# A change to a kernel

A Trainium2 kernel in raw Bass. Each change is traced through the code before it is run; then its result is given, and at the end why.

## The inputs

From the reference program:

~~~python
D_MODEL = 2048
BATCH = 1
SEQ = 256
DEPTH = 1
N_MEM = 256
BRANCH_W = 1024
N_BRANCH = 3
CHUNK = 128
SG_GROUPS = 8
SG_GROUP_W = BRANCH_W // SG_GROUPS
SSM_GROUP_W = 16
SSM_GROUPS = BRANCH_W // SSM_GROUP_W
SSM_STATE = 64
XA_HEADS = 4
XA_HEAD_DIM = BRANCH_W // XA_HEADS
N_IN = 7 * BRANCH_W + N_BRANCH * D_MODEL
EPS = 1e-6
DT_MIN = 1e-3
DT_MAX = 1e-1
EIG_CLIP = 1e-4
N_MIXERS = 2
GRID_W = 64
N_HEADS = 16
HEAD_DIM = D_MODEL // N_HEADS
WIN_H_MAX = 8
WIN_W = 16
CONV_WIDTH = 31
D_FF = 4 * D_MODEL
N_CONV_LAYERS = (DEPTH + N_MIXERS - 1) // N_MIXERS
N_NA_LAYERS = DEPTH // N_MIXERS
NORM_EPS = 1e-5
_drawn_inputs = setup_inputs
def setup_inputs(seed=0):
    out = dict(first_inputs(seed))
    for name, value in second_inputs(seed + 1).items():
        if name != "x":
            out[name + "_2"] = value
    return out
def setup_inputs(seed=0):
    import zlib
    import numpy as np
    out = dict(_drawn_inputs(seed))
    spreads = {}
    factors = {'mem_norm_g': 8.0,
     'sg_ln_g': 18.998,
     'sg_ln_b': 64.0,
     'ssm_a_re': 64.0,
     'ssm_a_im': 27.88,
     'ssm_log_dt': 28.112,
     'ssm_b_re': 38.296,
     'ssm_b_im': 38.296,
     'ssm_c_re': 37.992,
     'ssm_c_im': 38.536,
     'glu_w': 16.614,
     'glu_b': 64.0,
     'norm_mix_g_2': 6.061,
     'norm_ffn_g_2': 3.997,
     'final_norm_g_2': 7.809,
     'conv_b_pw1_2': 6.134,
     'conv_b_dw_2': 10.161,
     'conv_ln_g_2': 5.571,
     'conv_ln_b_2': 6.591,
     'conv_b_pw2_2': 4.078,
     'sg_b': 3.342}
    for name, (base, spread) in spreads.items():
        noise = np.random.default_rng([zlib.crc32(name.encode()), seed]).standard_normal(out[name].shape)
        drawn = base * np.exp(spread * noise) if base else spread * noise
        out[name] = __import__('jax').numpy.asarray(drawn.astype(out[name].dtype))
    for name, factor in factors.items():
        out[name] = (out[name] * factor).astype(out[name].dtype)
    return out
~~~

## The kernel

This version passes the check below. Parts that the changes do not touch are left out, as marked.

~~~python
import math
from contextlib import ExitStack
import numpy as np
import concourse.bass as bass
from concourse import mybir
F32 = mybir.dt.float32
F32R = mybir.dt.float32r
I32 = mybir.dt.int32
ALU = mybir.AluOpType
ACT = mybir.ActivationFunctionType
AX = mybir.AxisListType.X
T = 256
RAW, WN = 7, 4
CH = 1024
MAGIC = 12582912.0
C_OFF = {}
_n = 0
# ... lines 18 to 20 left out
    C_OFF[_name] = (_n, _w)
    _n += _w
NCONST = _n
class Job:
    def __init__(self, stage, t, kind, name, idx, nch):
        self.stage, self.t, self.kind, self.name, self.idx, self.nch = stage, t, kind, name, idx, nch
        self.banks, self.before, self.members = [], [], ()
# ... lines 28 to 33 stand in the diff
    held = [None] * 4
    b = 0
    def group(*members):
        nonlocal b
        for j in members:
            nb = 3 if j.stage in NEAR_S5 else 4
            for _ in range(2 if j.kind == "M" else 1):
                j.banks.append(b % nb)
                j.before.append(held[b % nb])
                held[b % nb] = j
                b = b % nb + 1
            if j.kind == "W":
                counts["comb"] += 1
                j.comb = counts["comb"]
                if j.stage not in ("p2", "dn"):
                    counts["half"] += 1
                    j.half = counts["half"]
            else:
                counts["evac"] += len(j.banks)
                j.evac = counts["evac"]
            jobs.append(j)
        for i in range(members[0].nch):
            for j in members:
                steps.append((j, i))
                j.end = len(steps)
# ... lines 59 to 86 left out
    def one(stage, t, kind, name, idx, nch):
        group(Job(stage, t, kind, name, idx, nch))
# ... lines 89 to 124 left out
    for t in range(2, 16):
        one("a", t, "T", "w_p1", t, 2)
        one("gt", t, "T", "w_p1", 16 + t, 2)
        for i, at in enumerate((6, 9, 12, 15, 15, 15)):
            if t == at:
                one("cv", ON_PE[i], "C", "w_cv", i, 1)
# ... lines 131 to 143 stand in the diff
STEP, JOBS = plan()
NC = len(STEP)
# ... lines 146 to 149 left out
AT = {(j.stage, j.t): j for j in JOBS}
def end(stage, t):
    return AT[stage, t].end
# ... lines 153 to 158 stand in the diff
ON_POOL = set(range(P1 + 3, P1_END + 12)) - set(range(P1_END, P1_END + 3)) - PLAIN
LOW_V, LOW_G, HIGH = {}, {}, {}
for _c in range(NC):
    HIGH[_c] = HIGH.get(_c - 1, 0) + (_c not in PLAIN)
# ... lines 163 to 172 left out
LN_V, Z, Z_STEP = 48, 55, 4
# ... lines 174 to 178 left out
    def wait_ge(self, sem, v):
        if self.seen.get(id(sem), 0) < v:
            self.e.wait_ge(sem, v)
            self.seen[id(sem)] = v
    def own(self):
        self.n += 1
        return 1
class HiLo:
    def __init__(self, both, n):
        self.hi, self.lo = both[:, 0:n, :], both[:, n:2 * n, :]
        self.both = both.rearrange("p (h n) t -> p h n t", h=2)
def taps_plan():
    lanes, nxt, done, have, at, n_done = {}, 0, set(), 0, {}, 0
# ... lines 192 to 227 left out
OUT, FFN = first("out"), first("up")
# ... lines 229 to 231 left out
POST = end("out", 15)
HIGH_POST = range(POST + 3, POST + 11)
LN2 = P1_END
LAST_PAD = end("gt", 15)
HIGH_LN = range(LN2 + 4, LN2 + 10)
# ... lines 237 to 239 left out
def _build(nc, a, out, ctx):
    def sem(name):
        return ctx.enter_context(nc.semaphore(name))
    ctx.enter_context(nc.sbuf_tensor("arena", [128, 212800 // 4], F32))
    base = 16512
    def at(name, off, n, dt=F32):
        return nc.alloc_sbuf_tensor_at(name, [128, n], dt, offset=base + off)[:, :]
    K1 = 1024
    o_raw, o_wh = 0, RAW * 4 * K1
    o_H = (RAW + WN) * 4 * K1
    o_YA = o_H + 32 * K1
    o_YX = o_YA + 16 * K1
    o_YB = o_YX + 16 * K1
    o_X = o_YB + 16 * K1
    o_M = o_X + 16 * K1
    o_F = o_M + 16 * K1
    o_C = o_F + 40 * K1
    raw = at("raw", o_raw, RAW * CH).rearrange("p (s n) -> p s n", s=RAW)
    wl = at("wl", o_raw, RAW * CH, F32R).rearrange("p (s n) -> p s n", s=RAW)
    wh = at("wh", o_wh, WN * CH, F32R).rearrange("p (s n) -> p s n", s=WN)
# ... lines 260 to 264 left out
    Yr = tiles("Yr", o_YA, 48, F32R)
    Xf = tiles("Xf", o_X, 16)
    Mf = tiles("Mf", o_M, 16)
    cst = at("cst", o_C, NCONST)
    o = o_C + NCONST * 4
    ones = at("ones", o, 128)
# ... lines 271 to 298 left out
    KT = tiles("KT", o_X + 8 * K1, 8)
# ... lines 300 to 305 left out
    fold = [tiles(f"fold{i}", o_F + (8 + 4 * i) * K1, 4) for i in range(2)]
# ... lines 307 to 314 stand in the diff
    dg = at("dg", o_F + 35 * K1, 512).rearrange("p (n t) -> p n t", n=4)
    unit = at("unit", o_F + 37 * K1, 128)
    bank = [ctx.enter_context(nc.psum_tensor(f"bank{i}", [128, 512], F32))[:, :] for i in range(8)]
# ... lines 318 to 324 left out
    mgp = HiLo(Yr[:, 0:32, :], 16)
# ... lines 326 to 332 stand in the diff
    r_mem, r_x = Pb
    st = small[:, 32:64]
    rs_x, rs_mem = st[:, 0:2], st[:, 2:4]
# ... lines 336 to 341 stand in the diff
    def cvs(name):
# ... lines 343 to 347 left out
        return by_cos[i], by_sin[i]
# ... lines 349 to 359 stand in the diff
    s_sum, s_mean, s_eps, s_root, s_rstd = sem("s_sum"), sem("s_mean"), sem("s_eps"), sem("s_root"), sem("s_rstd")
    s_xdg, s_rb = sem("s_xdg"), sem("s_rb")
    s_ones, s_id = sem("s_ones"), sem("s_id")
# ... lines 363 to 378 left out
    s_sc, s_max, s_exp, s_soft, s_tr, s_pt, s_pv, s_o = (sem("s_sc"), sem("s_max"), sem("s_exp"), sem("s_soft"),
                                                         sem("s_tr"), sem("s_pt"), sem("s_pv"), sem("s_o"))
# ... lines 381 to 388 left out
    s_piv, s_mA, s_ctr, s_lsq, s_lnm = sem("s_piv"), sem("s_mA"), sem("s_ctr"), sem("s_lsq"), sem("s_lnm")
    s_lneps, s_lnroot, s_lns, s_lsil, s_cph, s_cpl = (sem("s_lneps"), sem("s_lnroot"), sem("s_lns"), sem("s_lsil"),
# ... lines 391 to 410 stand in the diff
        w.wait_ge(s_conv, sum(t <= max(ts) for t in ON_DVE))
        for t in ON_PE:
            if t in ts:
                w.wait_ge(s_evac, AT["cv", t].evac)
    def sync(e):
# ... lines 416 to 422 stand in the diff
            e.dma_start(a["padded"][i, :, :], wide[i]).then_inc(s_away, 16)
# ... lines 424 to 442 left out
        for c in range(1, NC + 1):
            if c == LAST_PAD - 2:
                shift(14)
# ... lines 446 to 452 stand in the diff
            if j is not None and j.t in ON_PE and j.t < 14:
# ... lines 454 to 464 left out
                e.dma_start(sgb[:, :, :], a["sgb"]).then_inc(s_sg, 16)
# ... lines 466 to 475 stand in the diff
        w.wait_ge(s_fin_a, 1)
        e.dma_start(out[:, 0, 0:1024], xt[:, 0, 0:1024]).then_inc(s_out, 16)
# ... lines 478 to 485 left out
    def gpsimd(e):
        w = Waits(e)
        def low(c):
            if c not in ON_POOL:
                return
            w.wait_ge(s_hi, HIGH[c])
            if c >= P1 + 3:
# ... lines 493 to 500 stand in the diff
            d, p = (x.rearrange("p r (a b) -> p r a b", a=16) for x in (cs, wpt))
# ... lines 502 to 512 left out
            e.tensor_tensor(p[:, 1, :, :], *sides(1, 1), ALU.mult).then_inc(s_p, w.own())
# ... lines 514 to 519 stand in the diff
                        channel_multiplier=1).then_inc(s_id, 1)
        for c in range(1, NC):
# ... lines 522 to 534 left out
            if c == S5:
# ... lines 536 to 550 stand in the diff
        def norm_across(n, dst):
            w.wait_ge(s_rb, n)
            e.activation(dst, bank[7][:, 0:T], ACT.Copy, scale=2048.0).then_inc(s_rstd, 1)
# ... lines 554 to 559 stand in the diff
# ... lines 560 to 562 left out
        def evac(j):
# ... lines 564 to 677 left out
            elif j.stage == "p2":
# ... lines 679 to 681 left out
                e.activation(h2.hi[:, t, :], Xf[:, t, :], ACT.Copy, scale=cv("ffn", t)).then_inc(s_h2h, 1)
                if t >= 8:
# ... lines 684 to 701 stand in the diff
# ... lines 702 to 814 left out
        for c in range(1, NC + 1):
            if c in (1, 2):
                for i in (2 * c - 2, 2 * c - 1):
                    e.activation(sq0[:, 4 * i:4 * i + 4, :], Xf[:, 4 * i:4 * i + 4, :], ACT.Square).then_inc(s_xq, 1)
# ... lines 819 to 826 stand in the diff
# ... lines 827 to 870 left out
            if ended(c - 1, "out") and c <= POST:
# ... lines 872 to 878 stand in the diff
            if c == POST:
# ... lines 880 to 882 left out
            if c == PIVOT:
                w.wait_ge(s_piv, 1)
                e.activation(mA, bank[7][:, 0:T], ACT.Copy, scale=4.0).then_inc(s_mA, 1)
            if c == LN2 - 1:
# ... lines 887 to 894 stand in the diff
                e.activation(xt[:, n % 2, n // 2 * 512:n // 2 * 512 + 512], bank[4 + n % 3], ACT.Copy).then_inc(s_xt, 1)
# ... lines 896 to 900 left out
    def vector(e):
        w = Waits(e)
        def low(c):
# ... lines 904 to 911 stand in the diff
# ... lines 912 to 919 left out
        def norm_rows(n, v):
            w.wait_ge(s_mean, n)
            e.tensor_scalar(v, bank[7][:, 0:2], 1e-6, None, ALU.add).then_inc(s_eps, 1)
            w.wait_ge(s_root, n)
            e.reciprocal(v, v).then_inc(s_v, w.own())
# ... lines 925 to 935 stand in the diff
# ... lines 936 to 949 left out
        def gated(j, n, other, pair, scale=None):
# ... lines 951 to 955 left out
            if scale is None:
                e.tensor_tensor(pair.lo[:, j.t, :], s, pair.hi[:, j.t, :].bitcast(F32), ALU.subtract).then_inc(s_gl, 1)
# ... lines 958 to 963 stand in the diff
# ... lines 964 to 1021 left out
                taps(("before", j.end))
# ... lines 1023 to 1053 left out
            elif j.stage == "p2":
# ... lines 1055 to 1066 left out
                else:
                    w.wait_ge(s_fqs, t)
                    e.tensor_tensor(keep[0], keep[0], scrB[t % 8], ALU.add).then_inc(s_fqs, 1)
            elif j.stage == "up":
# ... lines 1071 to 1091 stand in the diff
                        x = xt[:, h, g * 512:g * 512 + 512]
# ... lines 1093 to 1334 left out
        def out_first(t):
            w.wait_ge(s_psq, t + 1)
            if t == 0:
                e.tensor_scalar(keep[0], scrB[2], 1.0, None, ALU.mult).then_inc(s_psum, 1)
            else:
# ... lines 1340 to 1346 stand in the diff
            e.tensor_tensor(scrB[6], Xf[:, t, :], F0[:, t, :], ALU.mult).then_inc(s_v, w.own())
# ... lines 1348 to 1361 left out
        def post(c):
            j = AT["out", 15]
            p, ff, xf, xx = (bank[7][:, 2 * i:2 * i + 2] for i in range(4))
# ... lines 1365 to 1371 stand in the diff
            w.wait_ge(s_mean, 4)
            e.tensor_scalar(r, p, 1e-6, None, ALU.add).then_inc(s_eps, 1)
# ... lines 1374 to 1500 left out
        for i in range(4):
# ... lines 1502 to 1505 left out
            for c in ((0,), (1, 2), (3,), ())[i]:
                low(c)
# ... lines 1508 to 1515 stand in the diff
                evac(j)
# ... lines 1517 to 1576 left out
                e.tensor_scalar(cvs("wdw"), cvs("wdw"), 0.5, None, ALU.mult).then_inc(s_wdw, 1)
# ... lines 1578 to 1593 left out
# ... lines 1594 to 1606 stand in the diff
            x = xt[:, h, 1536:2048]
            e.scalar_tensor_tensor(x, x, rows_r[:, h:h + 1], finB[:, 1536:2048], ALU.mult, ALU.mult).then_inc(s_fin, 1)
# ... lines 1609 to 1612 left out
    def tensor(e):
        w = Waits(e)
        ACTS = {"bx": (hp0, s_x0l, 1, 0), "q": (hp0, s_x0l, 1, 0), "av": (hp, s_hl, 2, 0), "k": (mp, s_ml, 2, 0),
                "v": (mp, s_ml, 2, 0), "au": (hp, s_hl, 2, 0), "ag": (hp, s_hl, 2, 0), "g0": (hp, s_hl, 2, 0),
                "b0": (ya, s_gl, 1, 0), "xg": (hp, s_hl, 2, 0), "g2": (hp, s_hl, 2, 0), "b2": (yx, s_gl, 1, 8),
# ... lines 1618 to 1624 stand in the diff
            else:
                w.wait_ge(s_low_v, LOW_V[c])
        def ready(per, k):
            return k // per + 1 if per else NORMED_FOR[k]
# ... lines 1629 to 1645 stand in the diff
            if j.kind == "G":
                ins = chunk_for_all(j, i, s, r, pair, s_act, per)
            elif j.kind == "M":
# ... lines 1649 to 1659 stand in the diff
                        ins = e.matmul(dst, xl, rh, start=False, stop=last_part and kk == 1)
            elif j.kind == "W":
                dst = bank[j.banks[0]]
                w.wait_ge(s_hi, HIGH[c])
# ... lines 1664 to 1686 stand in the diff
            for kk in range(lead.kpc):
                k = lead.kpc * i + kk
                w.wait_ge(s_act, ready(per, k))
                for m, j in enumerate(lead.members):
                    if k == 0:
                        for before in j.before:
                            if before is not None and before.kind == "W":
                                w.wait_ge(s_comb, before.comb)
# ... lines 1695 to 1701 stand in the diff
                        e.matmul(both.rearrange("p (h t) -> p h t", h=2), lh, pair.both[:, :, k, :], start=a, stop=z,
# ... lines 1703 to 1713 left out
        def stats(src, col, first_part=False):
            for h in range(2):
# ... lines 1716 to 1724 stand in the diff
            w.wait_ge(s_rstd, n - 1)
# ... lines 1726 to 1754 left out
        def softmax(c):
# ... lines 1756 to 1774 left out
            elif i >= 10:
# ... lines 1776 to 1779 left out
                for m in range(2):
                    ins = e.matmul(bank[7][:, 0:T], Vn[:, m, n * 128:n * 128 + 128], pT[:, m, :], start=m == 0,
# ... lines 1782 to 1793 stand in the diff
# ... lines 1794 to 1816 left out
        for c in range(NC):
# ... lines 1818 to 1878 left out
            if c == LN2:
# ... lines 1880 to 1886 stand in the diff
# ... lines 1887 to 1910 left out
def kernel(**x):
# ... lines 1912 to 1920 left out
    def tilesM(w):
        k, n = w.shape
        return np.ascontiguousarray(w.reshape(k // 256, 2, 128, n // 512, 512).transpose(3, 0, 2, 1, 4)
                                    .reshape(n // 512, k // 256, 128, 1024))
# ... lines 1925 to 1929 left out
    wdw = x["conv_w_dw_2"][0].reshape(31, 16, 128).transpose(2, 1, 0).reshape(128, 496)
# ... lines 1931 to 1938 left out
    cst = np.ascontiguousarray(np.concatenate([parts[k] for k in C_OFF], axis=1))
# ... lines 1940 to 1954 left out
# ... lines 1955 to 1960 stand in the diff
        "xT": actT(x["x"]), "memT": actT(x["mem"]), "cst": cst, "BT": BT, "CT": CT,
# ... lines 1962 to 1968 left out
# ... lines 1969 to 1975 stand in the diff
# ... lines 1976 to 1983 left out
~~~

## The check

Each version is built for the chip and then run in the instruction-level simulator with its race detector on. The run must end, and the outputs must be finite and agree with the reference within bounds. A version can fail by a data race, a semaphore race, a deadlock, NaN or inf, wrong values, a read of memory that it has not written, or a refusal by the build. The simulator fills memory that was never written with NaN and refuses most reads of bytes that still belong to an earlier tile.

## Change 1, to the kernel above

~~~diff
--- before.py
+++ after.py
@@ -28,6 +28,12 @@
         self.end = self.half = self.comb = self.evac = self.col = self.grp = 0
         self.tells = False
 NEAR_S5 = ("au", "ag", "g0", "b0", "xg", "g2", "b2", "g1", "glu")
+PARTS = ("a", "b", "v1", "d", "v2", "c", "v4")
+BLOCKS = {"a": 0, "b": 1, "c": 2, "d": 3}
+LEFT = {"a": 1, "b": 3, "v1": 4, "d": 6, "v2": 5, "c": 0, "v4": 2}
+MADE = {"v1": 1, "b": 2, "v2": 3, "v4": 4}
+FREED = {"a": 1, "b": 3, "d": 4, "v2": 5, "v1": 7, "c": 8, "v4": 9}
+QUADS, UP_ALONE, PAIRS = 24, 11, 10
 def plan():
     steps, jobs = [], []
     counts = {"half": 0, "comb": 0, "evac": 0, "grp": 0}
@@ -131,13 +137,34 @@
     together("p2g", "w_p2g", [Job("p2", t, "W", "w_p2", 0, 8) for t in range(4)], 1, 2)
     for t in range(4, 16):
         one("p2", t, "W", "w_p2", t, 2)
-    for q in range(4):
-        if q == 0:
-            group(*[Job("up", t, "W", "w_up", t, 2) for t in range(4)])
-        for t in range(0 if q else 4, 16):
-            one("up", 16 * q + t, "W", "w_up", 16 * q + t, 2)
-        for g in range(4):
-            one("dn", 4 * q + g, "M", "w_dn", 4 * q + g, 8)
+    group(*[Job("up", t, "W", "w_up", t, 2) for t in range(4)])
+    for t in range(4, UP_ALONE):
+        one("up", t, "W", "w_up", t, 2)
+    in_turn = None
+    for m in range(QUADS):
+        for half in (PARTS[0:4], PARTS[4:7]):
+            for part in half:
+                j = Job("dq", (m, part), "S", "w_dq", m, 1)
+                j.banks = [PARTS.index(part)]
+                steps.append((j, BLOCKS.get(part)))
+                j.end = len(steps)
+                jobs.append(j)
+            t = UP_ALONE + 2 * m + (half[0] != "a")
+            u = Job("up", t, "W", "w_up", t, 2)
+            u.banks, u.before = [7], [in_turn]
+            in_turn = u
+            counts["comb"] += 1
+            counts["half"] += 1
+            u.comb, u.half = counts["comb"], counts["half"]
+            jobs.append(u)
+            for i in range(2):
+                steps.append((u, i))
+            u.end = len(steps)
+    held[:] = [j] * 4
+    for t in range(UP_ALONE + 2 * QUADS, 64):
+        one("up", t, "W", "w_up", t, 2)
+    for g in range(4):
+        one("dn", 12 + g, "M", "w_dn", g, 8)
     return steps, jobs
 ON_PE = (4, 7, 10, 13, 14, 15)
 ON_DVE = [t for t in range(16) if t not in ON_PE]
@@ -153,6 +180,38 @@
 def first(stage, t=0):
     return next(c for c in range(NC) if STEP[c][0] is AT[stage, t])
 P1, P1_END = first("p1g"), end("cv", 15)
+SW = AT["dq", (0, "a")].end - 1
+RAW2, WN2 = 12, 6
+def rings(n_old, n_new):
+    slot, before, last = {}, {}, {}
+    order = [(SW + i) % n_old for i in range(n_old)] + list(range(n_old, n_new))
+    for c in range(NC):
+        slot[c] = c % n_old if c < SW else order[(c - SW) % n_new]
+        before[c] = last.get(slot[c])
+        last[slot[c]] = c
+    return slot, before
+RS, RAW_BEFORE = rings(RAW, RAW2)
+HS, WH_BEFORE = rings(WN, WN2)
+LOADED = [c for c in range(NC) if STEP[c][1] is not None]
+LANDED, ASKED = {}, {}
+_n, _at = {}, 0
+for _c in LOADED:
+    LANDED[_c] = _n[RS[_c]] = _n.get(RS[_c], 0) + 1
+    if _c >= SW:
+        _at = max(_at, (RAW_BEFORE[_c] if RAW_BEFORE[_c] is not None else 0) + 1)
+        ASKED.setdefault(_at, []).append(_c)
+def unit_of(m, part):
+    return AT["dq", (m, part)].end - 1
+def ahead(c):
+    if c <= SW:
+        return range(c + 3, min(c + 4, NC))
+    return range(c + 3 if c == SW + 1 else c + 5, min(c + 6, NC))
+PAIR_LOW, PAIR_HIGH = {}, {}
+for _p in range(QUADS):
+    _e = AT["up", 2 * _p + 1].end
+    _l = min(_e + 3, AT["up", 2 * _p + 2].end)
+    PAIR_LOW[_l] = _p
+    PAIR_HIGH[max(_e + 1, _l - 1)] = _p
 def ended(c, stage):
     return next((j for j in ENDED.get(c, ()) if j.stage == stage), None)
 PLAIN = {c for c in range(NC) if STEP[c][0].kind == "C"}
@@ -307,8 +366,19 @@
     wide = [at(f"wide{i}", o_F + i * 1152, 288) for i in range(6)]
     shifted = [at(f"shifted{i}", o_YA + i * 4 * 284 * 4, 4 * 284).rearrange("p (g x) -> p g x", g=4) for i in range(6)]
     xt = at("xt", o_M, 4096).rearrange("p (h n) -> p h n", h=2)
-    finB = at("finB", o_YB, 2048)
-    unseen = [at(f"unseen{h}", o_F + (20 + 2 * h) * K1, 512) for h in range(2)]
+    finB = at("finB", o_H, 2048)
+    unseen = [at(f"unseen{h}", o_H + (8 + 2 * h) * K1, 512) for h in range(2)]
+    more_raw = (o_YB + 10 * K1, o_F + 35 * K1, o_F + 23 * K1, o_X, o_X + 4 * K1)
+    more_wh = (o_X + 8 * K1, o_X + 12 * K1)
+    RAWS = [raw[:, i, :] for i in range(RAW)] + [at(f"more_raw{i}", m, CH) for i, m in enumerate(more_raw)]
+    WLS = [wl[:, i, :] for i in range(RAW)] + [at(f"more_wl{i}", m, CH, F32R) for i, m in enumerate(more_raw)]
+    WHS = [wh[:, i, :] for i in range(WN)] + [at(f"more_wh{i}", m, CH, F32R) for i, m in enumerate(more_wh)]
+    hidden = [at(f"hidden{i}", m, 1792, F32R) for i, m in enumerate(
+        [o_YA + 7 * i * K1 for i in range(6)] + [o_F, o_F + 7 * K1, o_F + 28 * K1, o_F + 16 * K1])]
+    blocks = at("blocks", o, 1024).rearrange("p (n t) -> p n t", n=8)
+    upb = [at(f"upb{i}", m, T) for i, m in enumerate((o + 4 * K1, o + 5 * K1, o_YB + 14 * K1, o_YB + 15 * K1))]
+    zq = at("zq", o_F + 14 * K1, 512)
+    pq = cst[:, C_OFF["wdw"][0]:C_OFF["wdw"][0] + 512]
     extra = [at(f"extra{i}", o_F + (33 + i) * K1, T) for i in range(2)]
     keep = [at(f"keep{i}", o_F + 16 * K1 + i * K1, T) for i in range(4)]
     scrB = [at(f"scrB{i}", o_F + 20 * K1 + i * K1, T) for i in range(8)]
@@ -326,7 +396,6 @@
     h1 = HiLo(Hr, 16)
     cp = HiLo(Yr[:, 0:32, :], 16)
     h2 = HiLo(Hr, 16)
-    hid = HiLo(Yr[:, 0:32, :], 16)
     sums = small[:, 0:4].rearrange("p (c g) -> p c g", c=2)
     stat = small[:, 4:16]
     hb = small[:, 16:32]
@@ -336,6 +405,7 @@
     mA = keep[0]
     rows_sq = st[:, 18:26].rearrange("p (h g) -> p h g", h=2)
     rows_part, rows_r = st[:, 26:28], st[:, 28:30]
+    r2, minus_r2 = st[:, 30:32], st[:, 4:6]
     def cv(name, i=0):
         off = C_OFF[name][0] + i
         return cst[:, off:off + 1]
@@ -349,11 +419,10 @@
     S5_BANK = (3, 4, 5, 6)
     def row(ap):
         return ap.rearrange("p (o t) -> p o t", o=1)
-    s_raw = [sem(f"s_raw{i}") for i in range(RAW)]
+    s_raw = [sem(f"s_raw{i}") for i in range(RAW2)]
     s_cst0, s_cst, s_bc, s_sg, s_out = sem("s_cst0"), sem("s_cst"), sem("s_bc"), sem("s_sg"), sem("s_out")
     s_x = [sem(f"s_x{i}") for i in range(4)]
     s_mem = [sem(f"s_mem{i}") for i in range(4)]
-    s_xa = [sem(f"s_xagain{i}") for i in range(4)]
     s_v, s_a, s_p = sem("s_v"), sem("s_a"), sem("s_p")
     s_hi, s_low_v, s_low_g, s_mm = sem("s_hi"), sem("s_low_v"), sem("s_low_g"), sem("s_mm")
     s_half, s_comb, s_evac = sem("s_half"), sem("s_comb"), sem("s_evac")
@@ -391,20 +460,34 @@
                                                       sem("s_cph"), sem("s_cpl"))
     s_h2h, s_h2l, s_fq, s_fqs = sem("s_h2h"), sem("s_h2l"), sem("s_fq"), sem("s_fqs")
     s_hm, s_hidh, s_hidl = sem("s_hm"), sem("s_hidh"), sem("s_hidl")
+    s_sum_w, s_dq, s_pq, s_sq, s_comb4, s_r2 = (sem("s_sum_w"), sem("s_dq"), sem("s_pq"), sem("s_sq"),
+                                                    sem("s_comb4"), sem("s_r2"))
     s_tx, s_xt, s_oq, s_fin, s_fin_a = sem("s_tx"), sem("s_xt"), sem("s_oq"), sem("s_fin"), sem("s_fin_a")
     def kept(j):
         return None if j.kind == "C" else {"au": scr[2 * j.t % 4], "ag": scr[(2 * j.t + 1) % 4], "g0": scr[j.t % 4], "xg": scr[j.t % 4],
                 "g2": scr[j.t % 2], "b2": scr[2 + j.t % 2], "g1": Xf[:, j.t % 16, :], "glu": scr[j.t % 4],
                 "bg": scr[j.t % 4], "b1": scr[j.t % 4], "bx": uT[:, j.t % 8, :], "q": qT[:, j.t % 8, :],
                 "k": KT[:, j.t % 8, :], "b0": Mf[:, j.t % 16, :], "out": scrB[j.t % 2], "a": scrB[2 * j.t % 8],
-                "gt": scrB[(2 * j.t + 1) % 8], "up": scrB[j.t % 8]}[j.stage]
+                "gt": scrB[(2 * j.t + 1) % 8], "up": upb[j.t % 4]}[j.stage]
     def done(w, j):
         if j.grp:
             w.wait_ge(s_grp, j.grp)
         else:
             w.wait_ge(s_mm, j.end)
+    def landed(w, c):
+        w.wait_ge(s_raw[RS[c]], 16 * LANDED[c])
+    def raw_free(w, c):
+        if RAW_BEFORE[c] is not None:
+            w.wait_ge(s_mm, RAW_BEFORE[c] + 1)
+        else:
+            w.wait_ge(s_xt, 8)
+            w.wait_ge(s_fqs, 16)
+            w.wait_ge(s_eps, 5)
     def of(j):
         return bank[j.banks[0]][:, j.col:j.col + T]
+    def wide_hidden(t):
+        x, o = hidden[t // 2 % PAIRS], t % 2 * T
+        return x[:, o:o + T], x[:, 512 + o:512 + o + T]
     def slot(t):
         return bank[4 + t % 2][:, 0:T]
     def conv_done(w, ts):
@@ -416,7 +499,7 @@
         w = Waits(e)
         def chunk(c):
             j, i = STEP[c]
-            e.dma_start(raw[:, c % RAW, :], a[j.name][j.idx, i, :, :]).then_inc(s_raw[c % RAW], 16)
+            e.dma_start(RAWS[RS[c]], a[j.name][j.idx, i, :, :]).then_inc(s_raw[RS[c]], 16)
         def shift(t, between=()):
             i = ON_PE.index(t)
             w.wait_ge(s_pad, t + 1)
@@ -446,7 +529,10 @@
             if c == LAST_PAD:
                 shift(15, between=(LN2 + 1,))
                 chunk(LN2 + 2)
-            if c + RAW - 1 < NC and c not in (LAST_PAD - 2, LAST_PAD - 1):
+            for n in ASKED.get(c, ()):
+                raw_free(w, n)
+                chunk(n)
+            if c + RAW - 1 < SW and c not in (LAST_PAD - 2, LAST_PAD - 1):
                 w.wait_ge(s_mm, c)
                 chunk(c + RAW - 1)
             j = ended(c - 2, "gt")
@@ -466,10 +552,9 @@
             if c >= OUT - 10 and (c - OUT + 10) % 4 == 0 and c < OUT + 6:
                 i = (c - OUT + 10) // 4
                 w.wait_ge(s_mg, 32 + 4 * i + 4)
-                e.dma_start(Xf[:, 4 * i:4 * i + 4, :], a["xT"][:, 4 * i:4 * i + 4, :]).then_inc(s_xa[i], 16)
-            if c == FFN + 8:
-                w.wait_ge(s_lnm, 1)
-                w.wait_ge(s_rstd, 5)
+                e.dma_start(Xf[:, 4 * i:4 * i + 4, :], a["xT"][:, 4 * i:4 * i + 4, :]).then_inc(s_x[i], 16)
+            if c == end("up", 63) + 1:
+                w.wait_ge(s_mm, end("up", 63))
                 e.dma_start(finB, a["finB"]).then_inc(s_sg, 16)
         w.wait_ge(s_fin, 7)
         e.dma_start(out[:, 0, 1536:2048], xt[:, 0, 1536:2048]).then_inc(s_out, 16)
@@ -493,8 +578,7 @@
                 w.wait_ge(s_rstd, 4)
             if c >= P1_END + 3:
                 w.wait_ge(s_wide, 4)
-            e.tensor_tensor(wl[:, c % RAW, :], raw[:, c % RAW, :], wh[:, c % WN, :].bitcast(F32),
-                            ALU.subtract).then_inc(s_low_g, 1)
+            e.tensor_tensor(WLS[RS[c]], RAWS[RS[c]], WHS[HS[c]].bitcast(F32), ALU.subtract).then_inc(s_low_g, 1)
         def tables(n):
             k = n // 4 * 4 + Q_ORDER[n % 4]
             cs = wcs[n % 2]
@@ -514,6 +598,23 @@
             w.wait_ge(s_p, w.n)
             e.tensor_tensor(cs[:, 0, :], cs[:, 0, :], wpt[:, 1, :], ALU.subtract)
             e.tensor_tensor(cs[:, 1, :], cs[:, 1, :], wpt[:, 0, :], ALU.add).then_inc(s_tab, 1)
+        def sums(m):
+            n = {p: unit_of(m, p) for p in PARTS}
+            b = {p: RAWS[RS[n[p]]] for p in PARTS}
+            raw_free(w, n["v1"])
+            landed(w, n["a"])
+            landed(w, n["b"])
+            e.tensor_tensor(b["v1"], b["a"], b["b"], ALU.add).then_inc(s_sum_w, 1)
+            landed(w, n["d"])
+            w.wait_ge(s_sum_w, 4 * m + 1)
+            e.tensor_tensor(b["b"], b["b"], b["d"], ALU.add).then_inc(s_sum_w, 1)
+            raw_free(w, n["v2"])
+            w.wait_ge(s_sum_w, 4 * m + 2)
+            e.tensor_tensor(b["v2"], b["v1"], b["d"], ALU.add).then_inc(s_sum_w, 1)
+            raw_free(w, n["v4"])
+            landed(w, n["c"])
+            w.wait_ge(s_sum_w, 4 * m + 3)
+            e.tensor_tensor(b["v4"], b["v2"], b["c"], ALU.add).then_inc(s_sum_w, 1)
         e.memset(ident, 0.0).then_inc(s_p, w.own())
         w.wait_ge(s_p, w.n)
         e.affine_select(out=ident, in_=ident, compare_op=ALU.not_equal, fill=1.0, base=0, pattern=[[-1, 128]],
@@ -536,15 +637,23 @@
                 tables(0)
             if S5 <= c < S5 + 31 * S5_STEP and (c - S5) % S5_STEP == 0:
                 tables((c - S5) // S5_STEP + 1)
+        for m in range(QUADS):
+            sums(m)
     def scalar(e):
         w = Waits(e)
         def high(c):
             if c in PLAIN:
                 return
-            w.wait_ge(s_raw[c % RAW], 16 * (c // RAW + 1))
-            if c >= WN:
-                w.wait_ge(s_mm, c - WN + 1)
-            e.activation(wh[:, c % WN, :], raw[:, c % RAW, :], ACT.Copy).then_inc(s_hi, 1)
+            j = STEP[c][0]
+            if j.kind == "S" and j.t[1] in MADE:
+                w.wait_ge(s_sum_w, 4 * j.t[0] + MADE[j.t[1]])
+            else:
+                landed(w, c)
+            if WH_BEFORE[c] is not None:
+                w.wait_ge(s_mm, WH_BEFORE[c] + 1)
+            elif c >= SW:
+                w.wait_ge(s_tx, 8)
+            e.activation(WHS[HS[c]], RAWS[RS[c]], ACT.Copy).then_inc(s_hi, 1)
         def root(n, dst):
             w.wait_ge(s_eps, n)
             e.activation(dst, dst, ACT.Sqrt).then_inc(s_root, 1)
@@ -554,6 +663,15 @@
         def half(j, dst, **kw):
             w.wait_ge(s_mm, j.end)
             e.activation(dst, bank[j.banks[0]][:, T:2 * T], ACT.Copy, **kw).then_inc(s_half, 1)
+        def pair_free(p):
+            if p >= PAIRS:
+                w.wait_ge(s_mm, end("dq", (8 * ((p - PAIRS) // 8) + 4 + (p - PAIRS) % 8 // 2, "v4")))
+        def pair_high(p):
+            w.wait_ge(s_comb4, p + 1)
+            w.wait_ge(s_mm, FFN)
+            pair_free(p)
+            e.activation(hidden[p % PAIRS][:, 0:896], blocks[:, 0:7, :].rearrange("p n t -> p (n t)"),
+                         ACT.Copy).then_inc(s_hidh, 1)
         def gated(j, n, pair, **kw):
             s = kept(j)
             w.wait_ge(s_comb, j.comb)
@@ -684,18 +802,26 @@
                     w.wait_ge(s_fqs, t - 7)
                 e.activation(scrB[t % 8], Xf[:, t, :], ACT.Square).then_inc(s_fq, 1)
             elif j.stage == "up":
-                q, n = t // 16, t
-                if n < 8:
-                    w.wait_ge(s_fqs, 16)
+                if t < 4:
+                    w.wait_ge(s_o, 8)
+                elif t - 4 < 2 * QUADS:
+                    w.wait_ge(s_sq, t - 3)
                 else:
-                    w.wait_ge(s_hidl, n - 7)
+                    w.wait_ge(s_hidl, QUADS + t - 4 - 2 * QUADS + 1)
                 half(j, kept(j))
-                w.wait_ge(s_hm, n + 1)
-                w.wait_ge(s_mm, FFN + 64 * q)
-                e.activation(hid.hi[:, t % 16, :], kept(j), ACT.Copy).then_inc(s_hidh, 1)
+                if t >= 2 * QUADS:
+                    k = t - 2 * QUADS
+                    w.wait_ge(s_hm, k + 1)
+                    pair_free(t // 2)
+                    e.activation(wide_hidden(t)[0], kept(j), ACT.Copy).then_inc(s_hidh, 1)
+            elif j.stage == "dq":
+                m, part = j.t
+                if m % 4 == 3 and part == "a":
+                    w.wait_ge(s_mm, j.end)
+                    w.wait_ge(s_dq, m // 4 * 11)
+                    e.activation(pq, bank[0], ACT.Copy).then_inc(s_pq, 1)
             elif j.stage == "dn" and t >= 12:
                 g = t - 12
-                w.wait_ge(s_hidl, 64)
                 for h in range(2):
                     w.wait_ge(s_evac, j.evac - 1 + h)
                     if g >= 1:
@@ -819,8 +945,11 @@
             if c in (end("gt", 1), LAST_PAD):
                 for j in ENDED[c]:
                     evac(j)
-            if 4 < c + 3 < NC and c + 3 not in HIGH_POST and c + 3 not in HIGH_LN and c not in (LN2 - 1, LN2):
-                high(c + 3)
+            for n in ahead(c):
+                if 4 < n and n not in HIGH_POST and n not in HIGH_LN and c not in (LN2 - 1, LN2):
+                    high(n)
+            if c in PAIR_HIGH:
+                pair_high(PAIR_HIGH[c])
             if c not in (end("gt", 1), LAST_PAD):
                 for j in ENDED.get(c, ()):
                     evac(j)
@@ -872,7 +1001,7 @@
                 out_first(ended(c - 1, "out").t)
             if OUT + 8 <= c < OUT + 24:
                 t = c - OUT - 8
-                w.wait_ge(s_xa[t // 4], 16)
+                w.wait_ge(s_x[t // 4], 32)
                 if t >= 1:
                     w.wait_ge(s_xsum, t)
                 e.activation(scrB[7], Xf[:, t, :], ACT.Square).then_inc(s_xsq, 1)
@@ -887,8 +1016,6 @@
                 conv_squares(4)
             if c == LN2:
                 norm_conv()
-            if c == FFN + 3:
-                root(5, keep[1])
             if FFN + 6 < c <= FFN + 22 and (c - FFN) % 2 == 1:
                 n = (c - FFN - 7) // 2
                 w.wait_ge(s_tx, n + 1)
@@ -904,8 +1031,10 @@
             if c in ON_POOL or c in PLAIN:
                 return
             w.wait_ge(s_hi, HIGH[c])
-            e.tensor_tensor(wl[:, c % RAW, :], raw[:, c % RAW, :], wh[:, c % WN, :].bitcast(F32),
-                            ALU.subtract).then_inc(s_low_v, 1)
+            j = STEP[c][0]
+            if j.kind == "S":
+                w.wait_ge(s_sum_w, 4 * j.t[0] + {"a": 1, "b": 2, "v1": 3, "d": 3, "v2": 4, "c": 4, "v4": 4}[j.t[1]])
+            e.tensor_tensor(WLS[RS[c]], RAWS[RS[c]], WHS[HS[c]].bitcast(F32), ALU.subtract).then_inc(s_low_v, 1)
         def squares_folded(n):
             w.wait_ge(s_xq, 4 * n)
             e.tensor_tensor(sq0[:, 0:8, :], sq0[:, 0:8, :], sq0[:, 8:16, :], ALU.add).then_inc(s_v, w.own())
@@ -925,11 +1054,6 @@
             w.wait_ge(s_v, w.n)
             w.wait_ge(s_id, 1)
             across(v, 0, s_xdg)
-        def rstd(n, dst, eps):
-            w.wait_ge(s_mean, n)
-            e.tensor_scalar(dst, bank[7][:, 0:T], eps, None, ALU.add).then_inc(s_eps, 1)
-            w.wait_ge(s_root, n)
-            e.reciprocal(dst, dst).then_inc(s_rstd, 1)
         def scaled(i, buf, gname, r, s_scaled, s_high, pair, s_low):
             if i < 8:
                 e.scalar_tensor_tensor(buf[:, 2 * i, :], buf[:, 2 * i, :], cv(gname, 2 * i), r, ALU.mult, ALU.mult)
@@ -958,6 +1082,56 @@
             else:
                 e.scalar_tensor_tensor(pair.lo[:, j.t, :], s, scale, pair.hi[:, j.t, :].bitcast(F32), ALU.mult,
                                        ALU.subtract).then_inc(s_gl, 1)
+        def squared_blocks(t, s):
+            p = t // 2
+            w.wait_ge(s_hidl, p)
+            to = blocks[:, 1:8:6, :] if t % 2 == 0 else blocks[:, 0:3:2, :]
+            e.scalar_tensor_tensor(to, s.rearrange("p (h t) -> p h t", h=2), 0.0,
+                                   s.rearrange("p (h t) -> p h t", h=2), ALU.max, ALU.mult).then_inc(s_sq, 1)
+            if t % 2 == 1:
+                w.wait_ge(s_sq, t + 1)
+                e.tensor_tensor(blocks[:, 3:5, :], blocks[:, 1:3, :], blocks[:, 7:8, :].broadcast_to((128, 2, 128)),
+                                ALU.subtract).then_inc(s_v, w.own())
+                w.wait_ge(s_v, w.n)
+                e.tensor_tensor(blocks[:, 5, :], blocks[:, 4, :], blocks[:, 1, :], ALU.add).then_inc(s_v, w.own())
+                w.wait_ge(s_v, w.n)
+                e.tensor_tensor(blocks[:, 6, :], blocks[:, 5, :], blocks[:, 0, :], ALU.subtract).then_inc(s_comb4, 1)
+        def pair_low(p):
+            to = hidden[p % PAIRS]
+            w.wait_ge(s_hidh, p + 1)
+            w.wait_ge(s_comb4, p + 1)
+            e.tensor_tensor(to[:, 896:1792], blocks[:, 0:7, :].rearrange("p n t -> p (n t)"),
+                            to[:, 0:896].bitcast(F32), ALU.subtract).then_inc(s_hidl, 1)
+        def products_out(g, part):
+            b = dict(zip(PARTS, bank))
+            n, f = 11 * g, g % 2 * 1024
+            y = [[xt[:, h, f + 512 * i:f + 512 * i + 512] for i in range(2)] for h in range(2)]
+            def add(x, p, r, done):
+                w.wait_ge(s_dq, n + done)
+                e.scalar_tensor_tensor(x, p, r, x, ALU.mult, ALU.add).then_inc(s_dq, 1)
+            r, minus = [r2[:, h:h + 1] for h in range(2)], [minus_r2[:, h:h + 1] for h in range(2)]
+            w.wait_ge(s_mm, end("dq", (4 * g + 3, part)))
+            if part == "a":
+                w.wait_ge(s_rstd, 5)
+                w.wait_ge(s_xt, 8)
+                w.wait_ge(s_r2, 1)
+                add(y[0][0], b["a"], r[0], 0)
+            elif part == "b":
+                add(y[1][0], b["b"], r[1], 0)
+                add(y[1][1], b["b"], minus[1], 0)
+            elif part == "d":
+                add(y[0][1], b["d"], minus[0], 0)
+            elif part == "v2":
+                w.wait_ge(s_pq, g + 1)
+                e.tensor_tensor(zq, b["v2"], pq, ALU.subtract).then_inc(s_dq, 1)
+                add(y[1][0], zq, minus[1], 5)
+                e.tensor_tensor(pq, zq, b["v1"], ALU.subtract).then_inc(s_dq, 1)
+            elif part == "c":
+                add(y[0][0], b["c"], r[0], 1)
+            elif part == "v4":
+                add(y[1][0], b["v4"], r[1], 6)
+                add(y[0][1], pq, r[0], 7)
+                add(y[1][1], pq, r[1], 7)
         def evac(j):
             t, bk = j.t, bank[j.banks[0]]
             if j.stage == "bx":
@@ -1071,21 +1245,26 @@
                 s = kept(j)
                 add_half(j, s)
                 w.wait_ge(s_comb, j.comb)
-                w.wait_ge(s_rstd, 5)
-                e.tensor_tensor(s, s, keep[1], ALU.mult).then_inc(s_v, w.own())
-                w.wait_ge(s_v, w.n)
-                e.scalar_tensor_tensor(s, s, 0.0, s, ALU.max, ALU.mult).then_inc(s_hm, 1)
-                w.wait_ge(s_hidh, t + 1)
-                w.wait_ge(s_hm, t + 1)
-                e.tensor_tensor(hid.lo[:, t % 16, :], s, hid.hi[:, t % 16, :].bitcast(F32),
-                                ALU.subtract).then_inc(s_hidl, 1)
+                if t < 2 * QUADS:
+                    squared_blocks(t, s)
+                else:
+                    k = t - 2 * QUADS
+                    e.scalar_tensor_tensor(s, s, 0.0, s, ALU.max, ALU.mult).then_inc(s_hm, 1)
+                    w.wait_ge(s_hidh, QUADS + k + 1)
+                    w.wait_ge(s_hm, k + 1)
+                    hi, lo = wide_hidden(t)
+                    e.tensor_tensor(lo, s, hi.bitcast(F32), ALU.subtract).then_inc(s_hidl, 1)
+            elif j.stage == "dq":
+                if j.t[0] % 4 == 3:
+                    products_out(j.t[0] // 4, j.t[1])
             elif j.stage == "dn":
                 q, g = divmod(t, 4)
                 w.wait_ge(s_mm, j.end)
-                w.wait_ge(s_xt, 8)
+                w.wait_ge(s_dq, QUADS // 4 * 11)
                 for h in range(2):
                     x = xt[:, h, g * 512:g * 512 + 512]
-                    e.tensor_tensor(x, x, bank[j.banks[h]], ALU.add).then_inc(s_evac, 1)
+                    e.scalar_tensor_tensor(x, bank[j.banks[h]], r2[:, h:h + 1], x, ALU.mult,
+                                           ALU.add).then_inc(s_evac, 1)
                 if q == 3 and g < 3:
                     w.wait_ge(s_sg, 48)
                     for h in range(2):
@@ -1340,7 +1519,7 @@
                 w.wait_ge(s_psum, t)
                 e.tensor_tensor(keep[0], keep[0], scrB[2 + t % 2], ALU.add).then_inc(s_psum, 1)
         def out_second(t):
-            w.wait_ge(s_xa[t // 4], 16)
+            w.wait_ge(s_x[t // 4], 32)
             w.wait_ge(s_f0, t + 1)
             if t >= 1:
                 w.wait_ge(s_xfp, t)
@@ -1365,7 +1544,7 @@
             r, a, r2 = st[:, 0:2], st[:, 2:4], st[:, 4:6]
             w.wait_ge(s_comb, j.comb)
             w.wait_ge(s_mgl, 16)
-            w.wait_ge(s_xa[3], 16)
+            w.wait_ge(s_x[3], 32)
             e.scalar_tensor_tensor(Mf[:, 0, :], kept(j), cv("post", 15), Xf[:, 15, :], ALU.mult,
                                    ALU.mult).then_inc(s_xf15, 1)
             out_second(14)
@@ -1508,8 +1687,11 @@
         x_folded, mem_folded = squares_folded(1), squares_folded(2)
         main_setup, main_scales = s5_setup(), s5_scales()
         for c in range(1, NC + 1):
-            if c + 3 < NC and c not in (POST, LAST_PAD, LN2 - 1):
-                low(c + 3)
+            for n in ahead(c):
+                if c not in (POST, LAST_PAD, LN2 - 1):
+                    low(n)
+            if c in PAIR_LOW:
+                pair_low(PAIR_LOW[c])
             if c in (RX - 4, RX - 3):
                 next(x_folded, None)
             for j in ENDED.get(c, ()):
@@ -1594,13 +1776,18 @@
             if c == LN2:
                 norm_conv()
             if c == FFN + 3:
-                rstd(5, keep[1], 1e-5)
+                w.wait_ge(s_mean, 5)
+                e.tensor_scalar(r2, bank[7][:, 0:2], 1e-5, None, ALU.add).then_inc(s_eps, 1)
+                w.wait_ge(s_eps, 5)
+                e.reciprocal(r2, r2).then_inc(s_rstd, 1)
+                w.wait_ge(s_rstd, 5)
+                e.tensor_scalar(minus_r2, r2, -1.0, None, ALU.mult).then_inc(s_r2, 1)
         w.wait_ge(s_oq, 8)
         w.wait_ge(s_v, w.n)
         e.tensor_tensor(rows_r, rows_part, rows_sq[:, :, 3], ALU.add).then_inc(s_v, w.own())
         w.wait_ge(s_v, w.n)
         e.tensor_scalar(rows_r, rows_r, 1.0 / 2048, 1e-5, ALU.mult, ALU.add).then_inc(s_eps, 1)
-        w.wait_ge(s_root, 6)
+        w.wait_ge(s_root, 5)
         e.reciprocal(rows_r, rows_r).then_inc(s_rstd, 1)
         w.wait_ge(s_rstd, 6)
         for h in range(2):
@@ -1618,7 +1805,7 @@
                 "g1": (hp, s_hl, 2, 0), "glu": (gp, s_gpl, 1, 0), "bg": (hp, s_hl, 2, 0), "b1": (yb, s_gl, 1, 16),
                 "out": (mgp, s_mgl, 1, 0), "p1g": (h1, s_h1l, 1, 0), "a": (h1, s_h1l, 1, 0), "gt": (h1, s_h1l, 1, 0), "p2g": (cp, s_cpl, 0, 0),
                 "p2": (cp, s_cpl, 0, 0),
-                "up": (h2, s_h2l, 1, 0), "dn": (hid, s_hidl, 1, 0)}
+                "up": (h2, s_h2l, 1, 0), "dn": (None, s_hidl, 1, QUADS)}
         def low_there(c):
             if c in ON_POOL:
                 w.wait_ge(s_low_g, LOW_G[c])
@@ -1629,17 +1816,23 @@
         def chunk(c):
             j, i = STEP[c]
             pair, s_act, per, n0 = ACTS.get(j.stage, (None,) * 4)
-            n0 = j.t // 4 * 16 if j.stage == "dn" else n0
             if i == 0:
                 for before in j.before:
                     if before is not None and before.kind == "W":
                         w.wait_ge(s_comb, before.comb)
+                    elif before is not None and before.kind == "S":
+                        w.wait_ge(s_dq, QUADS // 4 * 11)
                     elif before is not None:
                         w.wait_ge(s_evac, before.evac)
             if j.kind == "C":
                 taps(c, j)
                 return
-            s, r = c % WN, c % RAW
+            if j.kind == "S":
+                product(c, j)
+                return
+            if j.stage == "up" and j.t == UP_ALONE:
+                w.wait_ge(s_eps, 5)
+            s, r = WHS[HS[c]], WLS[RS[c]]
             first_part, last_part = i == 0, i == j.nch - 1
             if j.kind != "W":
                 low_there(c)
@@ -1649,11 +1842,12 @@
                 for kk in range(2):
                     k = 2 * i + kk
                     w.wait_ge(s_act, n0 + k // per + 1)
-                    rh = wh[:, s, kk * 512:kk * 512 + 512]
-                    rl = wl[:, r, kk * 512:kk * 512 + 512]
+                    rh = s[:, kk * 512:kk * 512 + 512]
+                    rl = r[:, kk * 512:kk * 512 + 512]
+                    hi, lo = wide_hidden(2 * QUADS + k) if pair is None else (pair.hi[:, k, :], pair.lo[:, k, :])
                     for h in range(2):
-                        xh = pair.hi[:, k, h * 128:h * 128 + 128]
-                        xl = pair.lo[:, k, h * 128:h * 128 + 128]
+                        xh = hi[:, h * 128:h * 128 + 128]
+                        xl = lo[:, h * 128:h * 128 + 128]
                         dst = bank[j.banks[h]]
                         e.matmul(dst, xh, rh, start=first_part and kk == 0, stop=False)
                         e.matmul(dst, xh, rl, start=False, stop=False)
@@ -1664,23 +1858,47 @@
                 for kk in range(8):
                     k = 8 * i + kk
                     w.wait_ge(s_act, n0 + ready(per, k))
-                    e.matmul(dst.rearrange("p (h t) -> p h t", h=2), wh[:, s, kk * 128:kk * 128 + 128],
+                    e.matmul(dst.rearrange("p (h t) -> p h t", h=2), s[:, kk * 128:kk * 128 + 128],
                              pair.both[:, :, k, :], start=first_part and kk == 0, stop=last_part and kk == 7,
                              skip_group_check=True)
                 low_there(c)
                 for kk in range(8):
-                    ins = e.matmul(dst[:, 0:T], wl[:, r, kk * 128:kk * 128 + 128], pair.hi[:, 8 * i + kk, :],
+                    ins = e.matmul(dst[:, 0:T], r[:, kk * 128:kk * 128 + 128], pair.hi[:, 8 * i + kk, :],
                                    start=False, stop=last_part and kk == 7, skip_group_check=True)
             else:
                 dst = bank[j.banks[0]]
                 for kk in range(8):
                     k = 8 * i + kk
                     w.wait_ge(s_act, n0 + ready(per, k))
-                    lh = wh[:, s, kk * 128:kk * 128 + 128]
-                    ll = wl[:, r, kk * 128:kk * 128 + 128]
+                    lh = s[:, kk * 128:kk * 128 + 128]
+                    ll = r[:, kk * 128:kk * 128 + 128]
                     e.matmul(dst[:, 0:T], lh, pair.hi[:, k, :], start=first_part and kk == 0, stop=False)
                     e.matmul(dst[:, 0:T], lh, pair.lo[:, k, :], start=False, stop=False)
                     ins = e.matmul(dst[:, 0:T], ll, pair.hi[:, k, :], start=False, stop=last_part and kk == 7)
+            ins.then_inc(s_mm, 1)
+        def product(c, j):
+            m, part = j.t
+            g, d = divmod(m, 4)
+            dst = bank[PARTS.index(part)]
+            if d == 0 and g == 0:
+                w.wait_ge(s_comb, AT["up", UP_ALONE - 1].comb)
+                w.wait_ge(s_xt, 8)
+            elif d == 0:
+                w.wait_ge(s_pq, g)
+                w.wait_ge(s_dq, 11 * (g - 1) + FREED[part])
+            w.wait_ge(s_hidl, 8 * (m // 8) + 2 * d + 2)
+            w.wait_ge(s_hi, HIGH[c])
+            o = 128 * LEFT[part]
+            for i in range(2):
+                x = hidden[(8 * (m // 8) + 2 * d + i) % PAIRS]
+                rh = WHS[HS[c]][:, 512 * i:512 * i + 512]
+                e.matmul(dst, x[:, o:o + 128], rh, start=d == 0 and i == 0, stop=False)
+                e.matmul(dst, x[:, 896 + o:896 + o + 128], rh, start=False, stop=False)
+            low_there(c)
+            for i in range(2):
+                x = hidden[(8 * (m // 8) + 2 * d + i) % PAIRS]
+                ins = e.matmul(dst, x[:, o:o + 128], WLS[RS[c]][:, 512 * i:512 * i + 512], start=False,
+                               stop=d == 3 and i == 1)
             ins.then_inc(s_mm, 1)
         def chunk_for_all(lead, i, s, r, pair, s_act, per):
             n = len(lead.members)
@@ -1695,7 +1913,7 @@
                             elif before is not None:
                                 w.wait_ge(s_evac, before.evac)
                     o = (kk * n + m) * 128
-                    lh, ll = wh[:, s, o:o + 128], wl[:, r, o:o + 128]
+                    lh, ll = s[:, o:o + 128], r[:, o:o + 128]
                     a, z = k == 0 and j.col == 0, k == 15
                     if j.kind == "W":
                         both = bank[j.banks[0]]
@@ -1716,9 +1934,6 @@
                 ins = e.matmul(bank[7][:, col + h:col + h + 1], src[:, h * 128:h * 128 + 128], ones[:, 0:1],
                                start=first_part and h == 0, stop=False, skip_group_check=True)
             return ins
-        def mean(src):
-            w.wait_ge(s_ones, 1)
-            e.matmul(bank[7][:, 0:T], ones, src, start=True, stop=True).then_inc(s_mean, 1)
         def mean_squares(n):
             w.wait_ge(s_ones, 1)
             w.wait_ge(s_sum, n)
@@ -1782,12 +1997,12 @@
                                    stop=m == 1)
                 ins.then_inc(s_pv, 1)
         def taps(c, j):
-            w.wait_ge(s_raw[c % RAW], 16 * (c // RAW + 1))
+            landed(w, c)
             w.wait_ge(s_shift[j.idx % 3], 64 * (j.idx // 3 + 1))
             for m in range(8):
                 for g in range(4):
                     n = 32 * (8 * g + m)
-                    ins = e.matmul(bank[j.banks[0]][32 * g:32 * g + 32, 0:T], raw[:, c % RAW, n:n + 32],
+                    ins = e.matmul(bank[j.banks[0]][32 * g:32 * g + 32, 0:T], RAWS[RS[c]][:, n:n + 32],
                                    shifted[j.idx][:, g, 4 * m:4 * m + T], start=m == 0, stop=m == 7)
             ins.then_inc(s_mm, 1)
         def sum_of(bk, src, ts, first_part=False, last_part=False):
@@ -1880,7 +2095,7 @@
                 norm_conv()
             if c == FFN + 3:
                 w.wait_ge(s_fqs, 16)
-                mean(keep[0])
+                stats(keep[0], 0, first_part=True).then_inc(s_mean, 1)
             if FFN + 6 <= c < FFN + 22 and (c - FFN) % 2 == 0:
                 n = (c - FFN - 6) // 2
                 w.wait_ge(s_comb, AT["p2", 15].comb)
@@ -1955,6 +2170,7 @@
     seg = lambda i: w_in[:, 1024 * i:1024 * (i + 1)]
     gts = lambda i: w_in[:, 7168 + 2048 * i:7168 + 2048 * (i + 1)]
     wd = x["ffn_w_down_2"][0]
+    wq = np.ascontiguousarray(wd[0:256 * QUADS].reshape(QUADS // 8, 4, 2, 2, 128, 2, 2, 512).transpose(0, 5, 1, 3, 6, 4, 2, 7))
     wp = x["conv_w_pw1_2"][0].reshape(8, 2, 128, 32, 128)[:, :, :, (0, 16, 1, 17), :].transpose(0, 2, 1, 3, 4)
     wp2 = x["conv_w_pw2_2"][0].reshape(8, 2, 128, 16, 128)[:, :, :, 0:4, :].transpose(0, 2, 1, 3, 4)
     arrays = {
@@ -1969,7 +2185,7 @@
         "w_cv": CV.reshape(6, 1, 128, 1024), "w_out": tilesT(x["w_out"][0]), "w_p1": tilesT(x["conv_w_pw1_2"][0]), "w_p1g": np.ascontiguousarray(wp.reshape(1, 8, 128, 1024)), "w_p2": tilesT(x["conv_w_pw2_2"][0]),
         "w_p2g": np.ascontiguousarray(wp2.reshape(1, 8, 128, 1024)),
         "w_up": tilesT(x["ffn_w_up_2"][0]),
-        "w_dn": np.concatenate([tilesM(wd[2048 * i:2048 * (i + 1)]) for i in range(4)]),
+        "w_dn": tilesM(wd[256 * QUADS:]), "w_dq": wq.reshape(QUADS, 4, 128, 1024),
         "finB": np.ascontiguousarray(np.broadcast_to(x["final_norm_g_2"], (128, 2048))),
     }
     nc = bacc.Bacc("TRN2", target_bir_lowering=False, num_devices=1)
~~~

### Trace

1. Hunks in order.
 - Tables PARTS, LEFT, MADE, FREED. `plan` now makes 24 quads of seven products on banks 0..6, with `up` on bank 7 between them.
 - `rings`: raw ring 7→12, wh ring 4→6; ASKED, `ahead`, PAIR_LOW/HIGH.
 - Buffers: more_raw, more_wh, hidden (10 of 7 KiB), blocks, upb, zq, pq; finB and unseen move to o_H.
 - Semaphores s_sum_w, s_dq, s_pq, s_sq, s_comb4, s_r2 added; s_xa folded into s_x at 32.
 - GpSimd `sums`; ScalarE `pair_high` and pq; VectorE `squared_blocks`, `pair_low`, `products_out`, r2.
 - TensorE `product`, stats for mean 5; host `wq`.

2. Is the algebra right? For one pair, blocks 1, 0, 7, 2 hold A11, A12, A21, A22. Then b3=A11-A21, b4=A22-A21, b5=b4+A11, b6=b5-A12. The transpose in `wq` orders a, b, c, d as B11, B12, B21, B22. Sums give v1=B11+B12, b=B12+B22, v2=B11+B12+B22, v4=v2+B21. Then zq=Pv2-Pa and pq=zq-Pv1=A11·B12+(A22-A21+A11)·B22. Less Pd that is A11·B12+A12·B22. Pb-zq+Pv4 = A21·B11+A22·B21. pq-Pb = A21·B12+A22·B22. Pa+Pc is the first block. The signs in `add` (r or minus) agree with all four.

3. Scale. The relu square lets r² leave the product, so `r2` is the reciprocal of mean+eps with no root. `stats` gives tokens on partitions, matching `r2[:, h:h+1]`. One root call is gone and the last wait drops from 6 to 5, consistently.

4. s_dq counts, per group of 11: a 1, b 2-3, d 4, zq 5, y10 6, pq 7, c 8, v4 9, 10, 11. FREED a1 b3 d4 v2 5 v1 7 c8 v4 9 matches each last bank read. The reads of pq under v4 wait for n+7; the y10 adds under v2 and v4 wait for n+5 and n+6. The next overwrite of pq waits `m // 4 * 11`, so it follows add 11.

5. Raw ring. SW=FFN+22. a, b, v1, d are SW..SW+3, up SW+4,5, v2 SW+6, c SW+7, v4 SW+8. `low(SW)` runs at loop SW-3 and needs sum 1, whose v1 slot was SW-5: s_mm SW-4, reached. `low(SW+2)` at loop SW-1 needs sum 3, whose v2 slot was SW-1: s_mm SW. Step SW-1 needs only a low already issued, so no cycle forms. At SW+1, lows SW+4..6 need sum 4; the v4 and c slots are new and wait on s_xt 8, s_fqs 16 and s_eps 5, all complete by then. Steady state: sum 4 needs s_mm v2-9, while its low is issued at loop v2-5. That is met.

6. Are raws overwritten under a sum? In-place lows wait for sums a1, b2, v1 3, d3, v2 4, c4, v4 4, which are exactly each block's last use on GpSimd. `high(b)` waits for 2, so it sees b+d. DMA refills wait on s_mm of the last occupant.

7. wh ring: high(n) waits s_mm n-5 and is issued at loop n-5. SW+4 and SW+5 have no earlier occupant and wait on s_tx 8, after the Xf transposes. `ahead(SW+1)` covers SW+4..6, so no step is skipped.

8. Pairs. p=0: e=FFN+6, low and high both at FFN+7; ScalarE runs it before its evac, so VectorE's wait is met. p=4: high SW-1, low SW, before evac of up 10, which wants s_hidl 5. m=3 needs s_hidl 8: up 15 is in the first half of m=2, with low at e+3 while a(3) is step e+5. m=19 behaves the same with up 47. Reuse: p=10 waits for (4,v4) and is made after up 21 in m=5; p=18 waits for (12,v4), made in m=13; p=26 waits for (20,v4), which precedes up 52. No deadlock.

9. Tail. up 48..63 use s_hidl 24+k+1, and dn uses n0=24. up 52 waits for s_hidl 25, the last reader of its upb. up 59 follows held=dq, waiting for s_dq 66. finB waits s_mm of up 63, so h2 is dead. The removed s_hidl 64 wait guarded the old place of unseen; the evac chain past up 63 covers o_H.

10. Bytes. hidden 0..5 fill o_YA..+42 KiB; more_raw sits at o_YB+10..14 and upb at 14..16. In o_F: 0..14 hidden, 14..16 zq, 16..23 hidden, 23..27 raw, 28..35 hidden, 35..39 raw: disjoint. keep[0] lies under hidden 9, written after up 19, past the s_eps 5 wait of up 11. The value of o below blocks is in left-out lines, as is what follows wdw; pq takes 16 columns past its 496, after the conv work.

11. s_x at 32: the second DMA waits on s_mg, far past every user of the first load, so the count identifies it.

12. Does anything order the two reads of bank 0? ScalarE's `e.activation(pq, bank[0]` waits for a's end and s_dq 11g; VectorE's add of b["a"] waits for the same end and 11g. Neither waits for the other. The Trainium skill's PSUM page counts simultaneous ScalarE and VectorE reads of one bank and quadrant as a collision. Both are reads and no value is changed by their order; a detector pairing accesses with at least one write stays silent. TensorE's later write to the bank waits for both, by s_pq g and FREED 1.

13. Bank 7: up 11 waits s_eps 5, later ones wait for the previous comb. Banks 4..6 wait s_xt 8, banks 0..3 the comb of up 10.

14. Weighing: counts, algebra, rings and frees all close. The riskiest new writes are the in-place lows, closed by the s_sum_w table. The open place is the unordered pair of reads on bank 0, which would make this a bank conflict if reads alone are counted. The forecast leans to a pass, with that conflict as the main alternative.

Verdict before the run: it passes the check (chance of passing: 66 in 100).

### Result

The version failed with a data race.

~~~text
PsumBankConflict: PSUM bank conflict (core 0): DVE READ(bank0) and the earlier Activation READ(bank0) both use PSUM bank 0, partitions 0-31, and nothing orders them: the earlier instruction is Activation instruction #1111 and engine DVE is only synchronized with Activation instructions through #1110.
Prior Instruction I-4952 : ACT Activation out=[dt.float32@cst_56_set+224:[[832, 128], [1, 512]]] in=[dt.float32@bank0_set:[[512, 128], [1, 512]], 0, 1, 0] func=ActivationFunctionType.Copy  update:S[s_pq]++1
Current Instruction I-9982 : DVE TensorScalarPtr wait:S[s_r2]>=1 out=[dt.float32@xt_123_set:[[4096, 128], [1, 512]]] in=[dt.float32@bank0_set:[[512, 128], [1, 512]], dt.float32@small_59_set+62:[[64, 128], [1, 1]], dt.float32@xt_123_set:[[4096, 128], [1, 512]]] op0=AluOpType.mult reverse0=False op1=AluOpType.add reverse1=False apply_transpose=False is_tensor_scalar_addr=False is_scalar_tensor_tensor=True is_tensor_tensor_scan=False negate_second_output=False  update:S[s_dq]++1
~~~

## Trying a fix

Step 12 found it: ACT #1111, the `pq` copy of `bank[0]`, and DVE's `add(y[0][0], b["a"], r[0], 0)` are its two unordered reads. Two reads do count as a conflict. VectorE must wait for this group's `s_pq` in part "a"; the wait under "v2" is too late.

~~~diff
--- before.py
+++ after.py
@@ -1113,4 +1113,5 @@
             w.wait_ge(s_mm, end("dq", (4 * g + 3, part)))
             if part == "a":
+                w.wait_ge(s_pq, g + 1)
                 w.wait_ge(s_rstd, 5)
                 w.wait_ge(s_xt, 8)
~~~

`s_pq` at g + 1 means the copy of this group has finished, so the add follows it. ScalarE's copy needs only `s_mm` and `s_dq` at 11g, all given before VectorE's new wait, and its highs of that step feed lows VectorE has already issued, so no cycle should form. The other product banks have no ScalarE reader. What remains is a later fault that this stop hid, in the new buffers over left-out lines. Chance of passing: 77 in 100.

The patched version passed the check.

The pass confirms that the wait orders the two reads of bank 0; the patched version was not run on a chip. It cures the fault. The later wait under "v2" is now redundant. The forecast's "The other product banks have no ScalarE reader" holds for the products only: ScalarE also copies `bank[4 + n % 3]` into `xt`, earlier and ordered by `s_xt` 8, and it copies halves of `up` tiles out of banks 0 to 3 before the first product and after the last.

## Why change 1 failed

The Trainium skill's PSUM page gives the rule: ScalarE and VectorE must be ordered on one bank and quadrant, reads against reads included. Before the change the down projection's banks were read by VectorE's `e.tensor_tensor(x, x, bank[j.banks[h]], ALU.add)`, and no `pq` copy stood beside it. On a chip the page reports `PSUM_COLLISION` and mostly wrong data where two such reads overlap; here both reads wait for the same product and nothing orders one after the other (whether they overlap on a chip was not run).

The trace in hindsight. Step 12 went wrong after finding the fault. It named both reads, saw that "Neither waits for the other", and cited the page that counts two such reads as a collision. It then assumed that "a detector pairing accesses with at least one write stays silent", which nothing printed supports. The cited page was reason enough to forecast a failure.

Its remark that "no value is changed by their order" also misses the point. The page says that simultaneous readers mostly get wrong data, so the harm lies in the overlap.

Step 14 then ranked this certain unordered pair below a pass. The recount of steps 2, 4 and 5 holds: the seven-product algebra, the eleven `s_dq` increments with the `FREED` values, and the ring distances. Step 13 treated bank 7 and the hand-over of banks 0 to 6, but did not return to this pair. The patched version passed with that pair ordered and the rest of the change kept.

To carry over. When a change gives a ScalarE copy and a VectorE operation the same PSUM bank and quadrant, look for a wait, direct or through another engine, that makes one start only after the other has finished. A shared wait on the matmul orders neither, and on trn2 two reads collide as well.
